# A change to a kernel

A Trainium2 kernel in Tile for eight cores. Each change is traced through the code before it is run; then its result is given, and at the end why.

## The inputs

From the reference program:

~~~python
D_MODEL = 1024
BATCH = 1
SEQ = 256
DEPTH = 2
HEAD_DIM = 64
RET_HEADS = 4
RET_DIM = RET_HEADS * HEAD_DIM
SSD_HEADS = 8
SSD_HEAD_DIM = 64
SSD_INNER = SSD_HEADS * SSD_HEAD_DIM
SSD_GROUPS = 2
SSD_STATE = 64
SSD_CONV = 4
SSD_CONV_DIM = SSD_INNER + 2 * SSD_GROUPS * SSD_STATE
SB_HEADS = 4
SB_DIM = SB_HEADS * HEAD_DIM
D_MIX = RET_DIM + SSD_INNER + SB_DIM
IN_SPLITS = (RET_DIM, RET_DIM, RET_DIM, RET_DIM, SSD_INNER, SSD_CONV_DIM, SSD_HEADS, SB_DIM, SB_DIM, SB_DIM)
D_IN = 4 * RET_DIM + SSD_INNER + SSD_CONV_DIM + SSD_HEADS + 3 * SB_DIM
CHUNK = 128
Q_BLOCK = 128
D_FF = 3584
N_EXPERTS = 8
TOP_K = 2
ROPE_BASE = 10000.0
EPS = 1e-6
N_DENSE = (DEPTH + 1) // 2
N_MOE = DEPTH // 2
kernel_name = 'hybrid_retention_ssd_stickbreaking_moe'
_drawn_inputs = setup_float32
def setup_float32(seed: int = 0) -> dict:
    key = jax.random.key(0)
    ks = jax.random.split(key, 20)
    f32 = jnp.float32
    nrm = lambda k, shape, fan: jax.random.normal(k, shape, f32) * (fan ** -0.5)
    gain = lambda k, shape: 1.0 + 0.02 * jax.random.normal(k, shape, f32)
    dt = jnp.exp(jax.random.uniform(ks[6], (DEPTH, SSD_HEADS), f32) * (math.log(0.1) - math.log(0.001)) + math.log(0.001))
    return {
        'x': jax.random.normal(ks[0], (BATCH, SEQ, D_MODEL), f32),
        'norm1_w': gain(ks[1], (DEPTH, D_MODEL)),
        'w_in': nrm(ks[2], (DEPTH, D_MODEL, D_IN), D_MODEL),
        'ret_norm_w': gain(ks[3], (DEPTH, RET_DIM)),
        'ssd_conv_w': nrm(ks[4], (DEPTH, SSD_CONV, SSD_CONV_DIM), SSD_CONV),
        'ssd_conv_b': 0.01 * jax.random.normal(ks[5], (DEPTH, SSD_CONV_DIM), f32),
        'ssd_dt_bias': dt + jnp.log(-jnp.expm1(-dt)),
        'ssd_a_log': jnp.log(jax.random.uniform(ks[7], (DEPTH, SSD_HEADS), f32, 1.0, 16.0)),
        'ssd_d': gain(ks[8], (DEPTH, SSD_HEADS)),
        'ssd_norm_w': gain(ks[9], (DEPTH, SSD_INNER)),
        'w_out': nrm(ks[10], (DEPTH, D_MIX, D_MODEL), D_MIX),
        'norm2_w': gain(ks[11], (DEPTH, D_MODEL)),
        'ffn_w_gate': nrm(ks[12], (N_DENSE, D_MODEL, D_FF), D_MODEL),
        'ffn_w_up': nrm(ks[13], (N_DENSE, D_MODEL, D_FF), D_MODEL),
        'ffn_w_down': nrm(ks[14], (N_DENSE, D_FF, D_MODEL), D_FF),
        'moe_router': nrm(ks[15], (N_MOE, D_MODEL, N_EXPERTS), D_MODEL),
        'moe_w_gate': nrm(ks[16], (N_MOE, N_EXPERTS, D_MODEL, D_FF), D_MODEL),
        'moe_w_up': nrm(ks[17], (N_MOE, N_EXPERTS, D_MODEL, D_FF), D_MODEL),
        'moe_w_down': nrm(ks[18], (N_MOE, N_EXPERTS, D_FF, D_MODEL), D_FF),
        'final_norm_w': gain(ks[19], (D_MODEL,)),
    }
def setup_float32(seed=0):
    import zlib
    import numpy as np
    out = dict(_drawn_inputs(seed))
    spreads = {}
    factors = {'ret_norm_w': 3.046, 'ssd_conv_b': 3.13, 'ssd_d': 3.156, 'final_norm_w': 2.837}
    for name, (base, spread) in spreads.items():
        noise = np.random.default_rng([zlib.crc32(name.encode()), seed]).standard_normal(out[name].shape)
        drawn = base * np.exp(spread * noise) if base else spread * noise
        out[name] = jnp.asarray(drawn.astype(out[name].dtype))
    for name, factor in factors.items():
        out[name] = (out[name] * factor).astype(out[name].dtype)
    return out
def setup_inputs():
    return {k: jnp.asarray(v).astype(jnp.bfloat16) for k, v in setup_float32(0).items()}
~~~

## The kernel

This version passes the check below. Parts that the changes do not touch are left out, as marked.

~~~python
import ml_dtypes
import numpy as np
import concourse.bass as bass
from concourse import mybir
AF = mybir.ActivationFunctionType
OP = mybir.AluOpType
AX = mybir.AxisListType
BF = mybir.dt.bfloat16
F32 = mybir.dt.float32
I32 = mybir.dt.int32
EIGHT = ("core_a", "core_b", "hbm")
EPS = 1e-6
NEG = -1e30
CAP = 128
NBUF = 14
EXPLN = "natural_log_exp_and_others"
SILU = "silu_and_others"
def input_shard_spec():
    return {
        "norm2_w": (None, EIGHT),
        "ret_norm_w": (None, ("core_a", "core_b")),
        "ssd_dt_bias": (None, EIGHT),
# ... lines 23 to 60 left out
def kernel(tc, ins, outs):
# ... lines 62 to 71 left out
    with tc.sbuf_pool(name="cst", bufs=1) as cst, tc.sbuf_pool(name="wbig", bufs=1) as wb, \
            tc.sbuf_pool(name="wk", bufs=1) as wk, tc.psum_pool(name="ps", bufs=1) as pp:
        TAGS = {"A": 4, "B": 2, "C": 1, "W": 1}
        cyc = [0]
        def ps(cols=512, dt=F32, tag=None):
            if tag is None:
                tag = "AAAABBC"[cyc[0] % 7]
                cyc[0] += 1
            return pp.tile([128, cols], dt, name="ps" + tag, tag=tag, bufs=TAGS[tag])
        def wt(shape, dt, name, tag=None, bufs=1):
            return wk.tile(shape, dt, name=name, tag=tag or name, bufs=bufs)
        def cs(shape, dt, name, tag=None):
            return cst.tile(shape, dt, name=name, tag=tag or name, bufs=1)
        def PRE(name):
            tc.keep_in_program_order(nc.scalar.preload_act_table_set(name))
# ... lines 87 to 89 left out
        nc.scalar.dma_start(out=stn[:], in_=ins["norm1_w"][0].rearrange("(k p) -> k p", p=128))
        xtok = wt([128, 2, 1024], BF, "xtok", "P1")
        for b in range(2):
            nc.sync.dma_start(out=xtok[:, b, :], in_=ins["x"][0][b * 128:(b + 1) * 128, :])
        PRE(EXPLN)
        pct = cs([128, 16], F32, "pct")
        w_in = ins["w_in"]
        WD = [[], []]
        trig = cs([128, 256], F32, "trig")
        half_ = 2312 * blk + 64 * hq
        def load_win(l):
            src = w_in[l].rearrange("(k p) e -> p k e", p=128)
            wa = wb.tile([128, 2, 8, 256], BF, name=f"wa_{l}", tag="wbuf", bufs=NBUF)
            wc = wb.tile([128, 4096], BF, name=f"wc_{l}", tag="wbuf", bufs=NBUF)
            w1, wqk = wa[:, 0], wa[:, 1]
            wv = wc[:, 0:2048].rearrange("p (k c) -> p k c", k=8)
            e = nc.sync
            rec = WD[l].append
            def ld(dst, src_):
                rec(e.dma_start(out=dst, in_=src_))
            ld(wv[:, :, 64:65], src[:, :, bass.ds(2304 + pid, 1)])
            ld(wv[:, :, 0:64], src[:, :, bass.ds(512 + half_, 64)])
            ld(w1[:, :, 192:256], src[:, :, bass.ds(1536 + 64 * pid, 64)])
            ld(w1[:, :, 128:192], src[:, :, bass.ds(2176 + 64 * grp, 64)])
            if l == 0:
                for (c0, r0, off) in CV:
                    e.dma_start(out=st_[r0:r0 + 8, c0:c0 + 64], in_=cvw[:, :, bass.ds(off, 64)].rearrange("l k c -> (l k) c"))
            ld(wv[:, :, 128:192], src[:, :, bass.ds(2048 + 64 * grp, 64)])
            ld(wqk[:, :, 128:192], src[:, :, bass.ds(256 + half_, 64)])
            if l == 0:
                e.dma_start(out=pct[:], in_=pc_d[bass.ds(pid, 1)].rearrange("o p f -> p (o f)"))
                e.dma_start(out=trig[:], in_=tr_d[bass.ds(pid, 1)].rearrange("o p f -> p (o f)"))
            ld(wqk[:, :, 0:64], src[:, :, bass.ds(half_, 64)])
            ld(w1[:, :, 0:64], src[:, :, bass.ds(768 + 64 * hq, 64)])
            ld(w1[:, :, 64:128], src[:, :, bass.ds(1024 + 64 * pid, 64)])
            for a in (128, 0):
                nc.gpsimd.tensor_copy(wqk[:, :, a + 64:a + 96], wqk[:, :, a + 32:a + 64])
# ... lines 127 to 134 left out
        CV = ((64, 23, 64 * pid), (0, 23, 640 + 64 * grp), (0, 13, 512 + 64 * grp))
        for (c0, r0, off) in CV:
            nc.gpsimd.dma_start(out=st_[r0 + 8:r0 + 10, c0:c0 + 64], in_=cvb[:, bass.ds(off, 64)])
        W = [load_win(0)]
# ... lines 139 to 153 left out
        WOD = [[], []]
        def load_wout(l):
            wo = cs([128, 8, 128], BF, f"wo_{l}")
            s = ins["w_out"][l]
            WOD[l].append(nc.sync.dma_start(out=wo[64:128, :, :], in_=s[256:768, :].rearrange("(r p) d -> p r d", p=64)))
            WOD[l].append(nc.sync.dma_start(out=wo[0:64, 0:4, :], in_=s[0:256, :].rearrange("(r p) d -> p r d", p=64)))
            WOD[l].append(nc.sync.dma_start(out=wo[0:64, 4:8, :], in_=s[768:1024, :].rearrange("(r p) d -> p r d", p=64)))
            return wo
        def load_gu(tag, src, cols):
            t = wb.tile([128, 8, 512], BF, name=tag, tag="wbuf", bufs=NBUF)
            s = src.rearrange("(k p) f -> p k f", p=128)
            for q in range(4):
                PF.append(nc.sync.dma_start(out=t[:, 2 * q:2 * q + 2, 0:cols], in_=s[:, 2 * q:2 * q + 2, 0:cols]))
            return t
        def load_dn(src, rows):
            t = wb.tile([128, 4, 1024], BF, name="wd", tag="wbuf", bufs=NBUF)
            nf = rows // 128
            for q in range(nf):
                PF.append(nc.sync.dma_start(out=t[:, q, :], in_=src[q * 128:(q + 1) * 128, :]))
            if rows % 128:
                PF.append(nc.sync.dma_start(out=t[0:rows % 128, nf, :], in_=src[nf * 128:rows, :]))
            return t
        stl = cs([8, 128], BF, "stl")
        nc.sync.dma_start(out=stl[3:5, 0:64], in_=ins["ret_norm_w"][:, :])
        nc.sync.dma_start(out=stl[3:5, 64:128], in_=ins["ssd_norm_w"][:, :])
        nc.sync.dma_start(out=stl[1:3, :], in_=ins["norm2_w"][:, :])
        nc.sync.dma_start(out=stl[0:1, :], in_=ins["norm1_w"][1:2, bass.ds(128 * pid, 128)])
        WO = [load_wout(0)]
        PF = []
        FG = load_gu("wg", ins["ffn_w_gate"][0], 448)
        nc.sync.dma_start(out=FG[:, :, 448:512], in_=ins["ffn_w_up"][0].rearrange("(k p) f -> p k f", p=128)[:, :, 384:448])
        FU = load_gu("wu", ins["ffn_w_up"][0], 384)
        FD0 = len(PF)
        FD = load_dn(ins["ffn_w_down"][0], 448)
        FD1 = len(PF)
        WO.append(load_wout(1))
        MG, MU, MD = [], [], []
# ... lines 191 to 196 left out
        rt_b = cs([128, 8], BF, "rt_b")
        rare = [nc.sync.dma_start(out=rt_b[:], in_=ins["moe_router"][0])]
        fnw = cs([128, 128], BF, "fnw")
        rare.append(nc.sync.dma_start(out=fnw[:], in_=ins["final_norm_w"][:].partition_broadcast(128)))
        n2row = cs([128, 128], BF, "n2row")
        rare.append(nc.sync.dma_start(out=n2row[:], in_=ins["norm2_w"][1].partition_broadcast(128)))
        rtr = cs([128, 8], F32, "rtr")
        SYNC = mybir.DependencyInfo(mybir.DependencyClass.Sync, mybir.DependencyReason.DATA)
        nxt = [FD1 + 2]
        def gate(dmas, ins_):
            for d in dmas:
                tc.add_manual_dep(d.ins, ins_.ins.name, SYNC, reason="load window")
        def window(n, ins_):
            gate(PF[nxt[0]:nxt[0] + n], ins_)
            nxt[0] += n
# ... lines 212 to 214 left out
        def warm(n):
            for _ in range(n):
                i = nc.tensor.matmul(pw[:, 0:512], lhsT=identb, rhs=wmt[:], start=True, stop=True)
                tc.keep_in_program_order(i)
        def pow_rstd(out, in_):
            nc.scalar.activation(out, in_, AF.Ln, bias=epsb[0:out.shape[0], :])
            nc.scalar.activation(out, out, AF.Exp, scale=-0.5)
        def halves(x, n, tag):
            h = wt([128, 2, n], BF, tag)
            nc.vector.tensor_copy(h[:, 0, :], x)
            nc.vector.tensor_tensor(out=h[:, 1, :], in0=x, in1=h[:, 0, :], op=OP.subtract)
            return h
        def spread(p, h, col, c0):
            for q in range(2):
                nc.tensor.matmul(p[:, c0:c0 + 128], lhsT=h[:, q, col:col + 1].to_broadcast([128, 128]), rhs=identb, start=(q == 0), stop=(q == 1))
        def bcast(h, tag, ptag=None):
            p = ps(tag=ptag)
            for i in range(2):
                spread(p, h, i, i * 128)
            sb = wt([128, 256], F32, tag)
            nc.scalar.copy(sb[:], p[:, 0:256])
            return sb
# ... lines 237 to 243 left out
        def exchange(out_t, in_t, a2a=False):
            kw = {"rearrange": "R p S f -> S p R f"} if a2a else {"repeat": "R p f -> S p R f"}
            xn_[0] += 1
            with tc.collective(replica_groups=G8, shared_outs=[out_t], sems=1, stream=f"x{xn_[0]}") as cc:
                (r,) = cc.sems
                inc = cc.remote_dma_broadcast_einops(out_t, in_t, remote_sem=r, **kw)
                cc.wait_inc(r, inc, acquire=[out_t])
        def stats(gat, n, hs=(0, 1)):
            if n not in RS:
                RS[n] = (wt([128, 2], F32, f"ss{n}"), wt([128, 2], F32, f"rs{n}"))
            ss, rs = RS[n]
            v = gat[:, :, :, 128:130].bitcast(F32)
            c = slice(hs[0], hs[-1] + 1)
            nc.vector.tensor_reduce(out=ss[:, c], in_=v[:, c].rearrange("p b r o -> p b (r o)"), op=OP.add, axis=AX.X)
            pow_rstd(rs[:, c], ss[:, c])
            return rs
        RS = {}
        def ssq_pay(sq, scale_col, lo, hi, dst, ptag=None):
            p = ps(tag=ptag)
            for b in range(2):
                nc.tensor.matmul(p[:, b:b + 1], lhsT=sq[lo:hi, b * 128:(b + 1) * 128], rhs=scale_col[lo:hi, :], start=True, stop=True)
            return nc.vector.tensor_copy(dst, p[:, 0:2])
# ... lines 266 to 272 left out
        with tc.manual_schedule(engines={mybir.EngineType.PE, mybir.EngineType.DVE, mybir.EngineType.Activation}):
# ... lines 274 to 280 left out
            for k in (0, 1, 2, 6, 3, 4, 7, 5):
# ... lines 282 to 286 left out
                else:
                    nc.scalar.mul(xT0[:, k, 0:256], p[:, 0:256], n1f[:, k:k + 1])
            for _ in range(4):
                nc.tensor.matmul(pw[:, 0:512], lhsT=identb, rhs=wmt[:], start=True, stop=True)
# ... lines 291 to 307 left out
        ee = cs([128, 512], F32, "ee")
        def cmp(e, out, op, mul=1.0):
            e.tensor_scalar(out=out, in0=iota[:], scalar1=pidx[:, 0:1], scalar2=mul, op0=op, op1=OP.mult)
        nc.vector.tensor_copy(pidx[:], idb[:, 256:257])
        nc.vector.tensor_copy(iota[:], iotab)
# ... lines 313 to 329 left out
        def decay():
            nc.scalar.activation(dec[:, 0:128], far[:, 0:128], AF.Exp, scale=lgam, bias=dbias2[:, 0:1])
            nc.scalar.activation(dec[:, 128:256], far[:, 128:256], AF.Exp, scale=lgam, bias=dbias)
            nc.gpsimd.tensor_copy(dec[:, 256:384], dec[:, 0:128])
            cmp(nc.gpsimd, striub[:], OP.is_gt)
# ... lines 335 to 342 left out
        def conv_rows():
            pprm = ps(1024, BF, tag="B")
            nc.tensor.transpose(pprm[:, 0:64], st_[:, :], identb[0:64, 0:64])
            nc.vector.tensor_copy(prm[:], pprm[:, 0:64])
        def conv_diag1(k):
            nc.vector.tensor_scalar(out=dg1[0][:, k, :], in0=identb[0:64, 0:64], scalar1=prm[0:64, 13 + k:14 + k], scalar2=None, op0=OP.mult)
        def conv_diag():
            for k in range(4):
                nc.scalar.mul(dg2[0][:, k, :], identb, prm[:, 23 + k:24 + k])
        def conv_rest():
            nc.vector.tensor_scalar(out=dgd[0][64:128, :], in0=identb[64:128, 64:128], scalar1=sc[64:128, 2, 0:1], scalar2=None, op0=OP.mult)
            nc.vector.tensor_scalar(out=ncb1[:, 0, :], in0=prm[:, 21:23], scalar1=-1.0, scalar2=None, op0=OP.mult)
            nc.vector.tensor_scalar(out=ncb1[:, 1, :], in0=prm[:, 31:33], scalar1=-1.0, scalar2=None, op0=OP.mult)
        def own_x():
            for b in range(2):
                nc.tensor.matmul(pw[:, 128 + b * 128:256 + b * 128], lhsT=xtok[:, b, bass.ds(128 * pid, 128)], rhs=identb, start=True, stop=True)
            return nc.scalar.copy, (xres[:], pw[:, 128:384])
        def late_params():
            nc.tensor.matmul(pw[:, 0:5], lhsT=stl[0:5, :], rhs=identb[0:5, 0:5], start=True, stop=True)
        def mixer(l, xs, xb, rs, xres):
            w1, wqk, wv = W[l]
            V, A, T, G = nc.vector, nc.scalar, nc.tensor, nc.gpsimd
            mm = dict(skip_group_check=True)
            def proj(wt_, c0, m=128, tag=None):
                p = ps(tag=tag)
                for k in range(8):
                    T.matmul(p[0:m, 0:256], lhsT=wt_[:, k, c0:c0 + m], rhs=xs(k), start=(k == 0), stop=(k == 7))
                return p
# ... lines 371 to 405 left out
            def scores(p, start):
                T.matmul(p[:, 0:256], lhsT=kk[:, 0:128], rhs=qa[:], start=start, stop=True, **mm)
                T.matmul(p[:, 256:384], lhsT=kk[:, 128:256], rhs=qa[:, 128:256], start=False, stop=True, **mm)
            def weigh(p, v, w, lo=0, first=True):
                T.matmul(p[lo:lo + 64, 0:256], lhsT=v[:, 0, :], rhs=w[:, 0:256], start=first, stop=False, **mm)
                T.matmul(p[lo:lo + 64, 128:256], lhsT=v[:, 1, :], rhs=w[:, 256:384], start=False, stop=True, **mm)
            def fill(n):
                for _ in range(n):
                    T.matmul(pw[:, 128:512], lhsT=identb, rhs=wmt[:, 0:384], start=True, stop=True)
# ... lines 415 to 628 left out
        with tc.manual_schedule(engines={mybir.EngineType.PE, mybir.EngineType.DVE, mybir.EngineType.Activation}):
            pd = [ps(tag="A") for _ in range(4)]
            rs1 = stats(h1, 1)
            rh1 = halves(rs1[:], 2, "rh1")
            nc.scalar.preload_act_table_set(SILU)
# ... lines 634 to 652 left out
            def ffn_down(j):
                m = 128 if j < 3 else 64
                for d in range(8):
                    nc.tensor.matmul(pd[d // 2][:, (d % 2) * 256:(d % 2) * 256 + 256], lhsT=FD[0:m, j, d * 128:(d + 1) * 128], rhs=act[0:m, j, :],
                                     start=(j == 3 and d % 2 == 0), stop=(j == 2), skip_group_check=True)
# ... lines 658 to 662 left out
            for j in range(3):
                ffn_down(j)
        fpay = wt([128, 8, 256], BF, "fpay", "P1")
        for q in range(4):
            dst = fpay[:, 2 * q:2 * q + 2, :]
            src = pd[q][:, :].rearrange("p (a t) -> p a t", a=2)
            if q % 2:
                rin = nc.vector.tensor_copy(dst, src)
            else:
                nc.scalar.copy(dst, src)
        window(4, rin)
        warm(8)
# ... lines 675 to 686 left out
        h2 = send_x(x2, n1o, 2)
        rs2 = stats(h2, 2)
        x3 = mixer(1, lambda k: h2[:, :, k, 0:128], lambda k, b: h2[:, b, k, 0:128], rs2, x2)
        sq = wt([128, 256], BF, "sqx")
# ... lines 691 to 717 left out
        V, A, T, G = nc.vector, nc.scalar, nc.tensor, nc.gpsimd
# ... lines 719 to 737 left out
        with tc.manual_schedule(engines={mybir.EngineType.PE, mybir.EngineType.DVE, mybir.EngineType.Activation}):
# ... lines 739 to 750 left out
            T.matmul(pq[:, 2:3], lhsT=onesb[:], rhs=msko[:, 1:2], start=False, stop=True)
            V.tensor_tensor(out=mskb[:], in0=lgr, in1=top[:, :, 1:2].to_broadcast([128, 2, 8]), op=OP.is_ge)
            V.scalar_tensor_tensor(out=poso[:], in0=pq[:, 0:2], scalar=1.0, in1=msko[:], op0=OP.add, op1=OP.mult)
            V.tensor_scalar(out=cnt[:], in0=pq[:, 2:3], scalar1=float(CAP), scalar2=32.0, op0=OP.min, op1=OP.max)
            for b in range(2):
                V.tensor_scalar(out=oh[:, b, :], in0=iota[:], scalar1=poso[:, b:b + 1], scalar2=rs3[:, b:b + 1], op0=OP.is_equal, op1=OP.mult)
            T.matmul(pq[:, 16:24], lhsT=striub[:], rhs=mskb[:, 0, :], start=True, stop=True)
            T.matmul(pq[:, 24:32], lhsT=striub[:], rhs=mskb[:, 1, :], start=True, stop=False)
            T.matmul(pq[:, 24:32], lhsT=onesb[:], rhs=mskb[:, 0, :], start=False, stop=True)
            T.matmul(pq[:, 32:40], lhsT=onesb[:], rhs=mskb[:, 0, :], start=True, stop=False)
            T.matmul(pq[:, 32:40], lhsT=onesb[:], rhs=mskb[:, 1, :], start=False, stop=True)
            for _ in range(2):
                T.matmul(pw[:, 0:512], lhsT=identb, rhs=wmt[:], start=True, stop=True)
            nreg = nc.values_load(cnt[0:1, 0:1], engines=[mybir.EngineType.PE], min_val=32, max_val=CAP)
            sr = nc.tensor.shape_register(0)
            nc.tensor.move_shape([sr], [[(1, nreg)]])
            for q in range(2):
                for b in range(2):
                    for k in range(4 * q, 4 * q + 4):
                        T.matmul(pg[q][:, (k % 4) * CAP:(k % 4 + 1) * CAP].shape_from_register(sr), lhsT=mgx[:, k, b * 128:(b + 1) * 128],
                                 rhs=oh[:, b, :].shape_from_register(sr), start=(b == 0 and k % 4 == 0), stop=(b == 1),
                                 skip_group_check=True)
                if q:
                    for _ in range(2):
                        T.matmul(pw[:, 0:512], lhsT=identb, rhs=wmt[:], start=True, stop=True)
                dst = hg[:, 4 * q:4 * q + 4, :]
                src = pg[q][:, :].rearrange("p (k s) -> p k s", k=4)
                if q:
                    A.copy(dst, src)
                else:
                    V.tensor_copy(dst, src)
            V.scalar_tensor_tensor(out=posb[:], in0=pq[:, 16:32].rearrange("p (b e) -> p b e", b=2), scalar=1.0, in1=mskb[:], op0=OP.add, op1=OP.mult)
            V.tensor_reduce(out=cmx[:], in_=pq[:, 32:40], op=OP.max, axis=AX.X)
            V.tensor_tensor(out=g2_[:], in0=top[:, :, 1], in1=top[:, :, 0], op=OP.subtract)
            V.tensor_tensor(out=le[:], in0=le[:], in1=top[:, :, 0], op=OP.subtract)
            V.tensor_tensor(out=le[:], in0=le[:], in1=rs3[:], op=OP.mult)
            V.tensor_tensor(out=g2_[:], in0=g2_[:], in1=rs3[:], op=OP.mult)
            A.activation(ge[:], le[:], AF.Exp)
            A.activation(g2_[:], g2_[:], AF.Exp)
            A.preload_act_table_set(SILU)
            V.tensor_scalar(out=g2_[:], in0=g2_[:], scalar1=1.0, scalar2=None, op0=OP.add)
            V.reciprocal(g2_[:], g2_[:])
            V.tensor_tensor(out=ge[:], in0=ge[:], in1=g2_[:], op=OP.mult)
            V.tensor_copy(geh[:, 0, :], ge[:])
            V.tensor_tensor(out=geh[:, 1, :], in0=ge[:], in1=geh[:, 0, :], op=OP.subtract)
            for b in range(2):
                V.tensor_scalar(out=ohu[:, b, :], in0=iota[:], scalar1=poso[:, b:b + 1], scalar2=None, op0=OP.is_equal)
        S = wt([128, 8, 256], BF, "S")
        def gate_up(c):
            for (pt_, wt_) in ((pg[c % 2], MG[c]), (pu[c % 2], MU[c])):
                for j in range(4):
                    for k in range(8):
                        nc.tensor.matmul(pt_[:, j * CAP:(j + 1) * CAP].shape_from_register(sr), lhsT=wt_[:, k, j * 128:(j + 1) * 128],
                                         rhs=hg[:, k, :].shape_from_register(sr), start=(k == 0), stop=(k == 7))
            ma = wt([128, 512], F32, "ma", bufs=2)
            am = wt([128, 4, CAP], BF, "am", bufs=3)
            nc.scalar.activation(ma[:], pg[c % 2][:], AF.Silu)
            nc.vector.tensor_tensor(out=am[:].rearrange("p j s -> p (j s)"), in0=pu[c % 2][:], in1=ma[:], op=OP.mult)
            return am
        def down(c, am):
            jd = [(j, d) for j in range(4) for d in range(8)] if c < 6 else [(j, d) for d in range(8) for j in range(4)]
            for j, d in jd:
                    nc.tensor.matmul(yT[d // 4][:, (d % 4) * CAP:(d % 4 + 1) * CAP].shape_from_register(sr), lhsT=MD[c][:, j, d * 128:(d + 1) * 128],
                                     rhs=am[:, j, :].shape_from_register(sr), start=(c == 0 and j == 0 and d % 4 == 0), stop=(c == 6 and j == 3), skip_group_check=True)
        def build_s(q):
            p = ps(tag="C")
            for e in range(2):
                for b in range(2):
                    nc.tensor.matmul(p[:, (2 * e + b) * 128:(2 * e + b + 1) * 128], lhsT=posb[:, b, 2 * q + e:2 * q + e + 1].to_broadcast([128, 128]),
                                     rhs=identb, start=True, stop=True)
            nc.vector.tensor_scalar(out=S[:, 2 * q:2 * q + 2, :].rearrange("p e t -> p (e t)"), in0=p[:], scalar1=pidx[:, 0:1], scalar2=None, op0=OP.is_equal)
        def second_pass():
            pos2 = wt([128, 2], F32, "pos2")
            nc.vector.tensor_scalar(out=pos2[:], in0=poso[:], scalar1=-float(CAP), scalar2=None, op0=OP.add)
            oh2 = wt([128, 2, CAP], BF, "oh")
            ohu2 = wt([128, 2, CAP], BF, "ohu")
            for b in range(2):
                nc.vector.tensor_scalar(out=ohu2[:, b, :], in0=iota[:], scalar1=pos2[:, b:b + 1], scalar2=None, op0=OP.is_equal)
                nc.vector.tensor_scalar(out=oh2[:, b, :], in0=ohu2[:, b, :], scalar1=rs3[:, b:b + 1], scalar2=None, op0=OP.mult)
            hg2 = wt([128, 8, CAP], BF, "hg")
            for k in range(8):
                p = ps(tag="C")
                for b in range(2):
                    nc.tensor.matmul(p[:, 0:CAP], lhsT=mgx[:, k, b * 128:(b + 1) * 128], rhs=oh2[:, b, :], start=(b == 0), stop=(b == 1))
                nc.vector.tensor_copy(hg2[:, k, :], p[:, 0:CAP])
            p = ps(tag="C")
            for b in range(2):
                for q in range(2):
                    nc.tensor.matmul(p[:, 0:1], lhsT=ohu2[:, b, :], rhs=geh[:, q, b:b + 1], start=(b == 0 and q == 0), stop=(b == 1 and q == 1))
            gsl2 = wt([128, 1], F32, "gslot")
            nc.vector.tensor_copy(gsl2[:], p[:, 0:1])
            PRE(SILU)
            yac = wt([128, 8 * CAP], F32, "yac", "P1")
            nc.vector.memset(yac[:], 0.0)
            with tc.For_i(0, 3584, 512) as f0:
                wg = wb.tile([128, 8, 512], BF, name="wg", tag="wbuf", bufs=NBUF)
                wu = wb.tile([128, 8, 512], BF, name="wu", tag="wbuf", bufs=NBUF)
                wd = wb.tile([128, 4, 1024], BF, name="wd", tag="wbuf", bufs=NBUF)
                for t_, nm in ((wg, "moe_w_gate"), (wu, "moe_w_up")):
                    nc.sync.dma_start(out=t_[:], in_=ins[nm][0, 0].rearrange("(k p) f -> p k f", p=128)[:, :, bass.ds(f0, 512)])
                nc.sync.dma_start(out=wd[:], in_=ins["moe_w_down"][0, 0][bass.ds(f0, 512), :].rearrange("(f p) d -> p f d", p=128))
                pg2, pu2 = ps(tag="B"), ps(tag="B")
                for pt_, wt_ in ((pg2, wg), (pu2, wu)):
                    for j in range(4):
                        for k in range(8):
                            nc.tensor.matmul(pt_[:, j * CAP:(j + 1) * CAP], lhsT=wt_[:, k, j * 128:(j + 1) * 128], rhs=hg2[:, k, :],
                                             start=(k == 0), stop=(k == 7))
                ma = wt([128, 512], F32, "ma", bufs=2)
                am = wt([128, 4, CAP], BF, "am", bufs=3)
                nc.scalar.activation(ma[:], pg2[:], AF.Silu)
                nc.vector.tensor_tensor(out=am[:].rearrange("p j s -> p (j s)"), in0=pu2[:], in1=ma[:], op=OP.mult)
                y2 = [ps(tag="A"), ps(tag="A")]
                for d in range(8):
                    for j in range(4):
                        nc.tensor.matmul(y2[d // 4][:, (d % 4) * CAP:(d % 4 + 1) * CAP], lhsT=wd[:, j, d * 128:(d + 1) * 128], rhs=am[:, j, :],
                                         start=(j == 0), stop=(j == 3))
                for hf in range(2):
                    v = yac[:, hf * 512:(hf + 1) * 512]
                    nc.vector.tensor_tensor(out=v, in0=v, in1=y2[hf][:], op=OP.add)
            yTs2 = wt([128, 8, CAP], BF, "yTs", "J2")
            ypay2 = wt([128, 8, 128], BF, "ypay", "gb")
            for hf in range(2):
                nc.vector.tensor_copy(yTs2[:, 4 * hf:4 * hf + 4, :], yac[:, hf * 512:(hf + 1) * 512].rearrange("p (d s) -> p d s", d=4))
                p = ps(1024, BF, tag="B")
                for d in range(4):
                    nc.tensor.transpose(p[:, d * 128:(d + 1) * 128], yTs2[:, 4 * hf + d, :], identb)
                nc.vector.tensor_scalar(out=ypay2[:, 4 * hf:4 * hf + 4, :], in0=p[:, 0:512].rearrange("p (d s) -> p d s", d=4),
                                        scalar1=gsl2[:, 0:1], scalar2=None, op0=OP.mult)
            S2_ = wt([128, 8, 256], BF, "S2_", "E0")
            pid2 = wt([128, 1], F32, "pid2")
            nc.vector.tensor_scalar(out=pid2[:], in0=pidx[:], scalar1=float(CAP), scalar2=None, op0=OP.add)
            for q in range(4):
                p = ps(tag="C")
                for e in range(2):
                    for b in range(2):
                        nc.tensor.matmul(p[:, (2 * e + b) * 128:(2 * e + b + 1) * 128], lhsT=posb[:, b, 2 * q + e:2 * q + e + 1].to_broadcast([128, 128]),
                                         rhs=identb, start=True, stop=True)
                nc.vector.tensor_scalar(out=S2_[:, 2 * q:2 * q + 2, :].rearrange("p e t -> p (e t)"), in0=p[:], scalar1=pid2[:, 0:1], scalar2=None, op0=OP.is_equal)
            yrec2 = wt([128, 8, 128], BF, "yrec2", "gw2")
            exchange(yrec2[:], ypay2[:], a2a=True)
            p = ps(tag="C")
            for b in range(2):
                for e in range(8):
                    nc.tensor.matmul(p[:, b * 128:(b + 1) * 128], lhsT=S2_[:, e, b * 128:(b + 1) * 128], rhs=yrec2[:, e, :], start=(e == 0), stop=(e == 7))
            xm = nc.scalar.copy(x3t[:], p[:, 0:256])
            gate([nc.scalar.preload_act_table_set(EXPLN)], xm)
            nc.vector.tensor_tensor(out=x4[:], in0=x4[:], in1=x3t[:], op=OP.add)
        prev = None
        for c in range(7):
            am = gate_up(c)
            if c == 0:
                pgs = ps(tag="C")
                for b in range(2):
                    for q in range(2):
                        nc.tensor.matmul(pgs[:, 0:1], lhsT=ohu[:, b, :], rhs=geh[:, q, b:b + 1], start=(b == 0 and q == 0), stop=(b == 1 and q == 1))
                nc.vector.tensor_copy(gslot[:], pgs[:, 0:1])
            if c < 2:
                build_s(c)
            if prev is not None:
                down(c - 1, prev)
            prev = am
        down(6, prev)
        yTs = wt([128, 8, CAP], BF, "yTs", "J2")
        ypay = wt([128, 8, 128], BF, "ypay", "gb")
        with tc.manual_schedule(engines={mybir.EngineType.PE, mybir.EngineType.DVE, mybir.EngineType.Activation}):
            nc.vector.tensor_copy(yTs[:, 0:4, :], yT[0][:].rearrange("p (d s) -> p d s", d=4))
            nc.scalar.copy(yTs[:, 4:8, :], yT[1][:].rearrange("p (d s) -> p d s", d=4))
            for hf in range(2):
                p = ps(1024, BF, tag="A")
                for d in range(4):
                    nc.tensor.transpose(p[:, d * 128:(d + 1) * 128], yTs[:, 4 * hf + d, :], identb)
                ym = nc.vector.tensor_scalar(out=ypay[:, 4 * hf:4 * hf + 4, :], in0=p[:, 0:512].rearrange("p (d s) -> p d s", d=4),
                                             scalar1=gslot[:, 0:1], scalar2=None, op0=OP.mult)
            for q in range(2, 4):
                build_s(q)
        warm(2)
        yrec = wt([128, 8, 128], BF, "yrec")
        exchange(yrec[:], ypay[:], a2a=True)
        many = nc.values_load(cmx[0:1, 0:1], min_val=0, max_val=256)
        x4 = wt([128, 256], F32, "x4", "t0")
        ms4 = wt([128, 2], F32, "ms4")
        junk2 = wt([128, 128], BF, "junk2")
        pre = nc.scalar.preload_act_table_set(EXPLN)
        gate([pre], ym)
        pf2 = [ps(tag="A"), ps(tag="A")]
        for b in range(2):
            c_ = slice(b * 128, (b + 1) * 128)
            for e in range(8):
                nc.tensor.matmul(pf2[b][:, 0:128], lhsT=S[:, e, c_], rhs=yrec[:, e, :], start=(e == 0), stop=(e == 7))
            nc.vector.tensor_tensor(out=x4[:, c_], in0=pf2[b][:, 0:128], in1=x3t[:, c_], op=OP.add)
        def send_y():
            for b in range(2):
                c_ = slice(b * 128, (b + 1) * 128)
                epay32 = wt([128, 65], F32, f"epay{b}")
                epay = epay32[:].bitcast(BF)
                nc.scalar.activation(junk2[:], x4[:, c_], AF.Square, scale=1.0 / 32, accum_out=ms4[:, b:b + 1])
                nc.vector.tensor_tensor(out=epay[:, 0:128], in0=x4[:, c_], in1=fnw[:], op=OP.mult)
                nc.vector.tensor_copy(epay[:, 128:130].bitcast(F32), ms4[:, b:b + 1])
                exchange(eg32[:, b], epay32[:])
        eg32 = wt([128, 2, 8, 65], F32, "eg", "E1")
        send_y()
        with tc.If(many > CAP):
            second_pass()
            send_y()
        eg = eg32[:].bitcast(BF)
        yo = wt([128, 2, 8, 128], BF, "yo", "P1")
        for b in range(2):
            rs4 = stats(eg, 4, (b,))
            src = eg[:, b, :, 0:128]
            nc.scalar.mul(yo[:, b, 6:8], src[:, 6:8], rs4[:, b:b + 1])
            nc.vector.tensor_scalar(out=yo[:, b, 0:6], in0=src[:, 0:6], scalar1=rs4[:, b:b + 1], scalar2=None, op0=OP.mult)
            nc.sync.dma_start(out=outs[0][0, b * 128:(b + 1) * 128, :], in_=yo[:, b].rearrange("p r d -> p (r d)"))
~~~

## The check

Each version is built for the chip and then run in the instruction-level simulator with its race detector on. The run must end, and the outputs must be finite and agree with the reference within bounds. A version can fail by a data race, a semaphore race, a deadlock, NaN or inf, wrong values, a read of memory that it has not written, or a refusal by the build. The simulator fills memory that was never written with NaN and refuses most reads of bytes that still belong to an earlier tile. Tile gives a tile its slot at its first write; tiles of one tag take their slots in the order in which the code first writes them, while other ready work may be reordered; a deadlock over slots is found when the kernel is built.

## Change 1, to the kernel above

~~~diff
--- before.py
+++ after.py
@@ -948,15 +948,18 @@
                 nc.vector.tensor_copy(epay[:, 128:130].bitcast(F32), ms4[:, b:b + 1])
                 exchange(eg32[:, b], epay32[:])
         eg32 = wt([128, 2, 8, 65], F32, "eg", "E1")
+        eg = eg32[:].bitcast(BF)
+        def finish_y():
+            yo = wt([128, 2, 8, 128], BF, "yo", "P1")
+            for b in range(2):
+                rs4 = stats(eg, 4, (b,))
+                src = eg[:, b, :, 0:128]
+                nc.scalar.mul(yo[:, b, 6:8], src[:, 6:8], rs4[:, b:b + 1])
+                nc.vector.tensor_scalar(out=yo[:, b, 0:6], in0=src[:, 0:6], scalar1=rs4[:, b:b + 1], scalar2=None, op0=OP.mult)
+                nc.sync.dma_start(out=outs[0][0, b * 128:(b + 1) * 128, :], in_=yo[:, b].rearrange("p r d -> p (r d)"))
         send_y()
+        finish_y()
         with tc.If(many > CAP):
             second_pass()
             send_y()
-        eg = eg32[:].bitcast(BF)
-        yo = wt([128, 2, 8, 128], BF, "yo", "P1")
-        for b in range(2):
-            rs4 = stats(eg, 4, (b,))
-            src = eg[:, b, :, 0:128]
-            nc.scalar.mul(yo[:, b, 6:8], src[:, 6:8], rs4[:, b:b + 1])
-            nc.vector.tensor_scalar(out=yo[:, b, 0:6], in0=src[:, 0:6], scalar1=rs4[:, b:b + 1], scalar2=None, op0=OP.mult)
-            nc.sync.dma_start(out=outs[0][0, b * 128:(b + 1) * 128, :], in_=yo[:, b].rearrange("p r d -> p (r d)"))
+            finish_y()
~~~

### Trace

1. The diff, in order.
 - `eg = eg32[:].bitcast(BF)` moves from after the `tc.If` to just after `eg32` is created. It is a view of tag `E1`.
 - The old tail becomes `finish_y()`, with unchanged text: `yo` (tag `P1`), `stats(eg, 4, (b,))` (tiles `ss4` and `rs4`), one ACT multiply, one DVE multiply, and one store to `outs[0]` per half.
 - `finish_y()` is called after the first `send_y()`, before the `tc.If`.
 - The tail after the If is removed, and a second `finish_y()` is added inside the If, after its `send_y()`.
 - No PSUM tag, semaphore count or exchange number changes.

2. Names and views. `eg` is now taken before any write to `eg32`. A bitcast view of an unwritten tile already occurs at `epay = epay32[:].bitcast(BF)`, whose bytes are written afterwards, so a view needs no slot. The bytes that `finish_y` reads are `eg[:, b, :, 0:128]` and columns 128:130, in all eight rank slices. `exchange(eg32[:, b], epay32[:])` fills 65 F32 words, or 130 BF elements, per rank. Its wait, `cc.wait_inc(r, inc, acquire=[out_t])`, comes before them. Both b=0 and b=1 are sent by the first `send_y()`. The reads are covered.

3. `stats` called four times with n=4. On the first call, at b=0, `4 not in RS`, so `ss4` and `rs4` are made outside the If; the reduction writes column 0 and `pow_rstd` writes `rs4[:, 0:1]`. At b=1 the dictionary returns the same tiles and column 1 is written. Inside the If the same tiles are found and both columns are rewritten before they are read. The tiles are created outside the conditional and live into it, as `ms4` and `junk2` are. No unwritten column is read.

4. Activation tables. Before the first `finish_y`, `pre = nc.scalar.preload_act_table_set(EXPLN)` has been issued, and Ln and Exp both belong to `natural_log_exp_and_others`; the Trainium skill's page on the ScalarE activation LUTs puts both in that set. In the branch, `PRE(SILU)` serves the loop, and then the EXPLN load is tied before `xm`. `x4` depends on `x3t`, so the second `send_y` and `finish_y` come after that load. The If body is scheduled as one unit and rewrites `rs4`, so `PRE(SILU)` cannot slip ahead of the first Ln. The tables agree on both paths.

5. Tag `P1`, one slot. The old printed order at the end was `yac` (inside the If), then `yo`. The new order is `yo`, `yac`, `yo`. Per partition, `yo` is 2·8·128·2 = 4096 bytes and `yac` is 1024·4 = 4096 bytes, so the slot does not grow.
 - First `yo`: its last readers are the two stores, both before the If. It releases without needing the branch.
 - `yac`: `nc.vector.memset(yac[:], 0.0)` waits for both stores to complete. These need nothing from the branch.
 - Second `yo`: it waits for the last read of `yac`, the two `tensor_copy` into `yTs2`. Those come before the second exchange. No cycle appears.

6. Could an earlier `P1` holder still be needed by `second_pass`? The first `yo` now takes the slot before the branch, whereas `yac` took it after the `mgx` reads that build `hg2`. If `mgx` held `P1`, that would matter. The printed `P1` tiles before it are `xtok`, last read printed in `own_x`, and `fpay`, a payload of the dense stage. The tag of `mgx` is in left-out lines and is not guessed at. Of the tiles whose tags are printed, none of tag `P1` is read by `second_pass` except its own `yac`.

7. Can a peer's second broadcast overwrite `eg32` while this core still reads it for the first output? The branch condition comes from `cmx`, the maximum over all eight expert counts formed from `mskb`; each core takes the maximum over every expert, so cores with equal router results agree. Take core A, slow in its first `finish_y`, and core B, ahead in the branch.
 - B's second `send_y` squares `x4`, which needs `x3t`, which needs the matmuls over `yrec2[:, e, :]` for e=0..7.
 - `exchange(yrec2[:], ypay2[:], a2a=True)` therefore needs A's `ypay2`.
 - A's `ypay2` comes from `yTs2`, that from `yac`, and `yac` is not written until A's first `yo` is released, after both stores.
 - Both stores need both `yo` halves, and those need every read of `eg` by the ACT and DVE multiplies; the reductions feed `rs4`, so they are done as well.
 So B cannot write A's `eg32` in the second round before A's first reads are done. The `P1` reuse and the all-to-all order it, whatever the handshake inside the collective does.

8. Two writers of `outs[0]`. When the branch runs, rows 0–127 and 128–255 are each stored twice from `nc.sync`. The Trainium skill's page on DMA says two DMAs through one engine are not ordered by the queue, and that the completion semaphore is what orders them. Is there a wait? The second store reads the second `yo`, which needs slot `P1` after `yac`, and `yac` needs the first two stores completed. The chain in step 5 orders the pair by completion, so the later value remains.

9. Values. If `many <= CAP`, the branch is skipped and the first `finish_y` writes the result from the same `eg` that the old tail read. If `many > CAP`, `second_pass` adds into `x4`, the second `send_y` recomputes `ms4` and `epay`, and the second `finish_y` rescales the full sum and overwrites both halves. `ms4` column b is rewritten by the Square before it is copied. First-round `x4` is read only by the first `send_y`, and the in-place add waits for those reads within Tile's tracking. Both branches give what the old tail gave.

10. Engines and neighbours. The ACT multiply, DVE multiply and SP store are the same instructions on the same memories. The removed block took no manual wait with it. `many` is loaded before `pf2` and compared after `finish_y`; its register simply stays live longer, with no rewrite of `cmx` between.

11. Weighing. The riskiest new access is the peers' second write into `eg32` beside the first output's reads. It is closed by `nc.vector.memset(yac[:], 0.0)` on the reused slot `P1`, followed by `exchange(yrec2[:], ypay2[:], a2a=True)`. The residual doubt is an unseen `P1` tile still wanted in the branch, which would appear as a slot deadlock. Nothing printed shows one, so the forecast is that the version passes.

Verdict before the run: it passes the check (chance of passing: 84 in 100).

### Result

The version passed the check.

## Why change 1 passed

A near version deadlocked:

~~~text
concourse.bass_interp.DeadlockException: Deadlock detected!
Tile yac_2317 (needed by I-2318, InstMemset from kernel.py::844) is waiting for a slot of tag 'P1' of pool 'wk' (bufs=1); all of that tag's slots are held by yo_2234.
If the tiles on a line above must be live at the same time, raise bufs= for their tag or give some of them another tag.
Core 0, ins I-2319, BassTileLoopBlock from kernel.py::845 deadlocked waiting for instruction I-2318, InstMemset from kernel.py::844 to complete in instruction I-2319
Core 0, ins I-2445, InstTensorCopy from kernel.py::873 deadlocked waiting for instruction I-2441, InstTensorTensor from kernel.py::869 to complete in instruction I-2445
[cut]
~~~

From that version to this one:

~~~diff
--- before.py
+++ after.py
@@ -950,6 +950,6 @@
         eg32 = wt([128, 2, 8, 65], F32, "eg", "E1")
         eg = eg32[:].bitcast(BF)
-        yo = wt([128, 2, 8, 128], BF, "yo", "P1")
         def finish_y():
+            yo = wt([128, 2, 8, 128], BF, "yo", "P1")
             for b in range(2):
                 rs4 = stats(eg, 4, (b,))
~~~

The place where this could most easily break is tag `P1`, which has one slot for `yo`, then `yac` in `second_pass()`, then `yo` again. The line that keeps it right is `yo = wt([128, 2, 8, 128], BF, "yo", "P1")` standing inside `finish_y()`. Each call makes a separate tile. The first `yo` has its last readers, the two stores to `outs[0]`, before the `tc.If`, so its slot frees without the branch. `nc.vector.memset(yac[:], 0.0)` takes the slot, and the second `yo` takes it after the two `tensor_copy` reads of `yac`.

The near version made `yo` once, above the function. The same tile was then written and stored before the If and again after `second_pass()`, so its release waited on accesses that stand behind `yac`. The message names this: `yac_2317`, needed by I-2318, waits for `P1`, "all of that tag's slots are held by yo_2234". The loop block I-2319 waits on that memset. The deciding rule, that a slot frees only after the last access of its tile, comes from the language description of releases and is confirmed by the message.

The same reuse orders the second round. `yac` waits for both first stores, which need the first reads of `eg`. A peer's second broadcast needs this core's `ypay2`, made from `yac`.

On a chip. No chip run of this version is shown, and a pass in the simulator leaves that open.

The trace in hindsight. The forecast was right. Step 5 decided it: it listed `yo`, `yac`, `yo` as separate holders, and the near run shows what happens when the first and last are one tile. The sizes recount: 2·8·128·2 and 1024·4 are both 4096 bytes.

Step 4 is false in "the EXPLN load is tied before `xm`". `xm` is the copy issued first, and `gate` ties the load behind it, as `gate([pre], ym)` does for `pre`. So the dependence of `x4` on `x3t` does not place the second `send_y` after the load; for that the printed lines give only the load's place in the code ahead of it.

Step 6 left the tag of `mgx` open, on left-out lines; the pass settles that no slot deadlock arises there. Whether the test took the branch is not printed.

To carry over. When a tail is called both before and inside a conditional, check whether its tiles are made per call or once outside. With one slot per tag, a tile whose later accesses depend on a later holder of that tag can never release in time.
